# A change to a kernel

A Trainium2 kernel in Tile. Each change is traced through the code before it is run; then its result is given, and at the end why.

## The inputs

From the reference program:

~~~python
D_MODEL = 1024
BATCH = 1
SEQ = 1024
DEPTH = 1
D_RNN = 1024
N_LRU_BLOCKS = 16
LRU_BLOCK = D_RNN // N_LRU_BLOCKS
CONV_WIDTH = 4
LRU_C = 8.0
ATTN_GROUPS = ((128, 1), (512, 4), (2048, 16))
N_GROUPS = len(ATTN_GROUPS)
HEADS_PER_GROUP = 4
HEAD_DIM = 128
ATTN_WIDTH = N_GROUPS * HEADS_PER_GROUP * HEAD_DIM
ATTN_OUT_WIDTH = HEADS_PER_GROUP * HEAD_DIM
ROPE_DIM = HEAD_DIM // 4
ROPE_THETA = 500000.0
Q_BLOCK = 128
N_BRANCHES = 2
D_FF = ((8 * D_MODEL // 3 + 255) // 256) * 256
IN_WIDTH = 2 * D_RNN + 3 * ATTN_WIDTH + N_BRANCHES * D_MODEL
EPS = 1e-6
NEG = -1e30
kernel_name = "hawk_dilated_attn_hybrid_block"
_drawn_inputs = setup_inputs
def setup_inputs(seed: int = 0) -> dict:
    key = jax.random.key(seed)
    ks = jax.random.split(key, 24)
    f32 = jnp.float32
    def nrm(k, shape, fan_in):
        return jax.random.normal(k, shape, f32) * (fan_in ** -0.5)
    def gain(k):
        return 1.0 + 0.02 * jax.random.normal(k, (DEPTH, D_MODEL), f32)
    x = jax.random.normal(ks[0], (BATCH, SEQ, D_MODEL), f32)
    offset = jax.random.randint(ks[1], (BATCH, 1), 0, 4096, dtype=jnp.int32)
    positions = offset + jnp.arange(SEQ, dtype=jnp.int32)[None, :]
    u = jax.random.uniform(ks[2], (DEPTH, D_RNN), f32, 0.9, 0.999)
    a_base = u ** (1.0 / LRU_C)
    lru_lambda = jnp.log(a_base) - jnp.log1p(-a_base)
    return {
        "x": x,
        "positions": positions,
        "pre_mix_norm": gain(ks[3]),
        "w_in": nrm(ks[4], (DEPTH, D_MODEL, IN_WIDTH), D_MODEL),
        "conv_w": nrm(ks[5], (DEPTH, CONV_WIDTH, D_RNN), CONV_WIDTH),
        "conv_b": 0.01 * jax.random.normal(ks[6], (DEPTH, D_RNN), f32),
        "w_rg": nrm(ks[7], (DEPTH, N_LRU_BLOCKS, LRU_BLOCK, LRU_BLOCK), LRU_BLOCK),
        "b_rg": 0.01 * jax.random.normal(ks[8], (DEPTH, D_RNN), f32),
        "w_ig": nrm(ks[9], (DEPTH, N_LRU_BLOCKS, LRU_BLOCK, LRU_BLOCK), LRU_BLOCK),
        "b_ig": 0.01 * jax.random.normal(ks[10], (DEPTH, D_RNN), f32),
        "lru_lambda": lru_lambda,
        "w_lru_proj": nrm(ks[11], (DEPTH, D_RNN, D_MODEL), D_RNN),
        "w_attn_proj": nrm(ks[12], (DEPTH, ATTN_OUT_WIDTH, D_MODEL), ATTN_OUT_WIDTH),
        "w_out": nrm(ks[13], (DEPTH, D_MODEL, D_MODEL), D_MODEL),
        "post_mix_norm": gain(ks[14]),
        "pre_ffn_norm": gain(ks[15]),
        "w_ffn_gate": nrm(ks[16], (DEPTH, D_MODEL, D_FF), D_MODEL),
        "w_ffn_up": nrm(ks[17], (DEPTH, D_MODEL, D_FF), D_MODEL),
        "w_ffn_down": nrm(ks[18], (DEPTH, D_FF, D_MODEL), D_FF),
        "post_ffn_norm": gain(ks[19]),
    }
def setup_inputs(seed=0):
    import zlib
    import numpy as np
    out = dict(_drawn_inputs(seed))
    spreads = {}
    factors = {'b_rg': 8.0,
     'b_ig': 8.0,
     'post_mix_norm': 3.489,
     'pre_ffn_norm': 3.426,
     'post_ffn_norm': 4.918}
    for name, (base, spread) in spreads.items():
        noise = np.random.default_rng([zlib.crc32(name.encode()), seed]).standard_normal(out[name].shape)
        drawn = base * np.exp(spread * noise) if base else spread * noise
        out[name] = __import__('jax').numpy.asarray(drawn.astype(out[name].dtype))
    for name, factor in factors.items():
        out[name] = (out[name] * factor).astype(out[name].dtype)
    return out
~~~

## The kernel

This version passes the check below. Parts that the changes do not touch are left out, as marked.

~~~python
import math
from contextlib import ExitStack, contextmanager
import concourse.bass as bass
import concourse.tile as tile
from concourse import mybir
from concourse._compat import with_exitstack
F32 = mybir.dt.float32
F32R = mybir.dt.float32r
I32 = mybir.dt.int32
AF = mybir.ActivationFunctionType
OP = mybir.AluOpType
PSUM = bass.MemoryType.PSUM
DRAM = bass.MemoryType.DRAM
S = 1024
D = 1024
KT = D // 128
NT = S // 128
NH = 4
NG = 3
DFF = 2816
NF = DFF // 128
EPS = 1e-6
NEG = -1e30
LRU_C = 8.0
QSCALE = 128 ** -0.5
WARM = 16
PRE = 4
PRE1 = 2
W4 = 2
P1B = 2
HB = (0, 1, 10, 19)
STEPS = tuple((s.split()[0], int(s.split()[1])) for s in "s0 0,e0 2,s1 2,e1 3,st 3,s2 3,e2 5,w2 6,mg 5,w1 6,v0 7,m0 8,a0 8,a1 8,w0 10,a2 11,a3 12,a4 14,a5 14".split(","))
STEPS0 = tuple((s.split()[0], int(s.split()[1])) for s in "s0 -3,e0 -3,s1 -2,e1 -2,st 0,s2 -1,e2 -1,mg 1,w2 1,w1 1,m0 4,w0 5,v0 -1,a0 4,a1 4,a2 5,a3 8,a4 8,a5 8".split(","))
EP0 = 178
EARLYA = ((188, (-3,)),)
EARLYW = ((185, 0), (189, 1))
UT = 2
EARLYP = {6: (0,), 7: (1,)}
ORDER = [(s[0], int(s[1])) for s in "t6 h1 p2 p3 x5 h0 t7 x6 x4 h2 x7 h3".split()]
# ... lines 40 to 43 left out
V_CB, V_BR, V_BI, V_LAM, V_CW, V_GP, V_END = 0, 8, 16, 24, 32, 64, 72
C_ID, C_M, C_M2, C_INV, C_SGN, C_END = 0, 128, 384, 512, 513, 514
def two_pi_parts():
    import numpy as np
    c1 = np.floor(2 * np.pi * 2 ** 9) / 2 ** 9
    c2 = np.floor((2 * np.pi - c1) * 2 ** 22) / 2 ** 22
    c3 = 2 * np.pi - c1 - c2
    return float(c1), float(c2), float(c3)
@with_exitstack
def block(ctx, tc, a, out):
    nc = tc.nc
    V, A, G, T = nc.vector, nc.scalar, nc.gpsimd, nc.tensor
    const = ctx.enter_context(tc.tile_pool(name="const", bufs=1))
    sm = ctx.enter_context(tc.tile_pool(name="sm", bufs=2))
    wctx = ExitStack()
    wp = wctx.enter_context(tc.tile_pool(name="wp", bufs=3, reuse_waits="tile"))
    vctx = ExitStack()
    vp = vctx.enter_context(tc.tile_pool(name="vp", bufs=2, reuse_waits="tile"))
    xctx = ExitStack()
    xf = xctx.enter_context(tc.tile_pool(name="xf", bufs=1, reuse_waits="tile"))
    rctx = ExitStack()
    w0p = rctx.enter_context(tc.tile_pool(name="w0p", bufs=2, reuse_waits="tile"))
    sctx = ExitStack()
    sp = sctx.enter_context(tc.tile_pool(name="sp", bufs=1, reuse_waits="tile"))
    bp = None
    hctx = ExitStack()
    hp = hctx.enter_context(tc.tile_pool(name="hp", bufs=4, side="right", reuse_waits="tile"))
    pp = ctx.enter_context(tc.tile_pool(name="pp", bufs=8, space=PSUM))
    dp = ctx.enter_context(tc.tile_pool(name="dp", bufs=1, space=DRAM))
    def b4(name, dt=F32, shape=(128, 1024)):
        return bp.tile(list(shape), dt, name=name, tag="b4")
    def ps(name="ps"):
        return pp.tile([128, 512], F32, name=name, tag="ps")
    def f(t):
        return t.bitcast(F32)
    def split(src, hi, lo, he=None, le=None):
        if he is G:
            G.tensor_scalar(hi, src, 1.0, 0.0, op0=OP.mult, op1=OP.add)
        else:
            A.activation(hi, src, AF.Copy)
        (le or V).tensor_sub(lo, src, f(hi))
    last_ld = [None]
    def load(dst, src):
        if last_ld[0] is None:
            last_ld[0] = nc.sync.dma_start(dst, src)
        else:
            with tc.issue_after(last_ld[0].ins):
                last_ld[0] = nc.sync.dma_start(dst, src)
    def wraw(name="wraw", shape=(128, 1024)):
        return wp.tile(list(shape), F32, name=name, tag="wraw", bufs=2)
    def load_split(src, hi, lo, he=None, le=None, raw=None):
        raw = raw or wraw()
        load(raw, src)
        split(raw, hi, lo, he, le)
    def wunit(src, n=1024, he=None, le=None, raw=None):
        hi = wp.tile([128, n], F32R, name="whi", tag="whi")
        lo = wp.tile([128, n], F32R, name="wlo", tag="wlo")
        load_split(src, hi, lo, he, le, raw and raw("wr"))
        return hi, lo
    def h_tiles(name):
        ts = [hp.tile([128, 4, 1024], F32R, name=f"{name}{u}", tag="h16") for u in range(2)]
        return ts, [ts[k // 4][:, k % 4, :] for k in range(KT)]
    def mm3(o, terms, first=True, last=True):
        n = len(terms)
        for i, (lh, ll, rh, rl) in enumerate(terms):
            T.matmul(o, lh, rh, start=(first and i == 0), stop=False)
            T.matmul(o, lh, rl, start=False, stop=False)
            T.matmul(o, ll, rh, start=False, stop=(last and i == n - 1))
    def gain_bc(ap, name, eng=None, mk=None):
        t = (mk or b4)(name)
        (eng.dma_start if eng else load)(t, bass.AP(tensor=ap.tensor, offset=ap.offset, ap=[[0, 128], [1, D]]))
        return t
    warm = sm.tile([128, 1], F32, name="warm", bufs=1)
    V.memset(warm, 1.0)
    A.activation(warm, warm, AF.Sqrt)
    epsc = sp.tile([128, 1], F32, name="epsc")
    V.memset(epsc, EPS)
    gneg, gpos = (sp.tile([128, 8], F32, name=n) for n in ("gneg", "gpos"))
    wz = sp.tile([128, 640], F32R, name="wz")
    V.memset(f(wz), 0.0)
    ones = sp.tile([128, 128], F32, name="ones")
    V.memset(ones, 1.0)
    pw = ps("pw")
    def keep_warm(n):
        for i in range(n):
            T.matmul(pw, wz[:, 0:128], wz[:, 128:640], start=True, stop=True)
    keep_warm(WARM)
    A.dma_start(gpos, a["vecs"][:, V_GP:V_END])
    cst = const.tile([128, C_END], F32, name="cst")
    A.dma_start(cst, a["consts"])
    vec = const.tile([128, V_GP], F32, name="vec")
# ... lines 135 to 138 left out
    def vcol(base, i):
        return vec[:, base + i:base + i + 1]
    last_act = [None]
    last_dve = [None]
    last_rb = [None]
    def rstd_of(ss):
        v = sm.tile([128, 1], F32, name="rv", bufs=4)
        V.tensor_scalar(v, ss, 1.0 / D, EPS, op0=OP.mult, op1=OP.add)
        s = sm.tile([128, 1], F32, name="rs", bufs=4)
        last_act[0] = A.activation(s, v, AF.Sqrt)
        r = sm.tile([128, 1], F32, name="rr", bufs=4)
        V.reciprocal(r, s)
        q = sm.tile([128, 1], F32, name="rq", bufs=4)
        V.scalar_tensor_tensor(q, r, v, r, op0=OP.mult, op1=OP.mult)
        V.tensor_scalar(q, q, -0.5, 1.5, op0=OP.mult, op1=OP.add)
        o = sm.tile([128, 1], F32, name="ro", bufs=4)
        last_dve[0] = V.tensor_mul(o, r, q)
        return o
    def norm_rows(src, gain, xn=None):
        if xn is None:
            xn = b4("xn")
        ss = sm.tile([128, 1], F32, name="ss", bufs=4)
        A.activation(xn, src, AF.Square, accum_out=ss)
        V.scalar_tensor_tensor(xn, src, rstd_of(ss), gain, op0=OP.mult, op1=OP.mult)
        return xn
    def nat(t, g):
        if g == 0:
            return t
        if g == 1:
            return t.rearrange("p (n i r) -> p n r i", n=2, r=4)
        return t.rearrange("p (m j) -> p j m", j=8)
    def srt(t, g):
        if g == 0:
            return t
        if g == 1:
            return t.rearrange("p (n r i) -> p n r i", n=2, r=4)
        return t.rearrange("p (j m) -> p j m", j=8)
    def half_in(p, g):
        if g == 0:
            return p
        if g == 1:
            return p.rearrange("p (i r) -> p r i", r=4)
        return p.rearrange("p (m j) -> p j m", j=8)
    def half_out(t, g, u):
        if g < 2:
            v = t[:, 512 * u:512 * u + 512]
            return v if g == 0 else v.rearrange("p (r i) -> p r i", r=4)
        return t.rearrange("p (j m) -> p j m", j=8)[:, :, 64 * u:64 * u + 64]
    def w_terms(w, k_, xh, xl, u, base=0):
        wh, wl = w
        c = slice(512 * u, 512 * u + 512)
        return [(wh[:, base + 128 * k:base + 128 * k + 128], wl[:, base + 128 * k:base + 128 * k + 128],
                 xh[k][:, c], xl[k][:, c]) for k in range(k_)]
    class Quad:
        pool = up = X = None
        P1B, W4 = 2, 1
        NAMES = dict(P1="b11", P2="b21", P6="t2", P7="t3", P5="t1", P3="b22", P4="t4")
        w = None
        def __init__(self, src, out, start=None, done=None):
            self.src, self.out, self.start, self.done = src, out, start, done
        def unit(self, src, names):
            hi = wp.tile([128, 1024], F32R, name="whi", tag="whi")
            lo = wp.tile([128, 1024], F32R, name="wlo", tag="wlo")
            split(src, hi, lo)
            for s, n in enumerate(names):
                c = slice(512 * s, 512 * s + 512)
                self.w[n] = hi[:, c], lo[:, c]
        def raw(self, s, name=None):
            if name:
                raw = Quad.pool.tile([128, 1024], F32, name=name)
            else:
                raw = wp.tile([128, 1024], F32, name="wraw", tag="wraw", bufs=2)
            load(raw, self.src[s])
            return raw
        def pre(self, name=None):
            self.w = {}
            self.unit(self.raw(0, name), ("P1", "P2"))
        def prep(self):
            r0, r1 = self.raw(0), self.raw(1)
            lo_, hi_ = slice(0, 512), slice(512, 1024)
            sa = Quad.pool.tile([128, 1024], F32, name="sa")
            sb = Quad.pool.tile([128, 1024], F32, name="sb")
            G.tensor_add(sb[:, lo_], r1[:, lo_], r1[:, hi_])
            G.tensor_sub(sa[:, lo_], sb[:, lo_], r0[:, lo_])
            G.tensor_sub(sa[:, hi_], r0[:, lo_], r1[:, lo_])
            G.tensor_sub(sb[:, hi_], r0[:, hi_], sa[:, lo_])
            if self.w is None:
                self.w = {}
                self.unit(r0, ("P1", "P2"))
            self.unit(sa, ("P6", "P7"))
            self.unit(sb, ("P5", "P3"))
            h4 = Quad.pool.tile([128, 512], F32R, name="w4h", bufs=Quad.W4)
            l4 = Quad.pool.tile([128, 512], F32R, name="w4l")
            split(r1[:, hi_], h4, l4)
            self.w["P4"] = h4, l4
        def mm(self, p):
            bank = ps("pq")
            wh, wl = self.w[p]
            xh, xl = Quad.X[self.NAMES[p]]
            mm3(bank, [(wh[:, 128 * k:128 * k + 128], wl[:, 128 * k:128 * k + 128],
                        xh[:, k, :], xl[:, k, :]) for k in range(4)])
            return bank
        def start_mm(self):
            self.b = self.mm("P1"), self.mm("P2")
        def keep(self):
            self.p1 = Quad.pool.tile([128, 512], F32, name="p1", bufs=Quad.P1B)
            A.activation(self.p1, self.b[0], AF.Copy)
        def head(self):
            self.start_mm()
            self.keep()
        def first(self):
            if self.start:
                self.start()
            self.out(0, 0, self.b[1], self.p1)
        def body(self):
            def plus(bank, x):
                y = Quad.up.tile([128, 512], F32, name="uw", bufs=3)
                V.tensor_add(y, bank, x)
                return y
            u2 = plus(self.mm("P6"), self.p1)
            yield
            w = plus(self.mm("P5"), u2)
            yield
            self.out(0, 1, self.mm("P3"), w)
            yield
            bank = self.mm("P7")
            self.out(1, 1, bank, w)
            v = plus(bank, u2)
            yield
            self.out(1, 0, self.mm("P4"), v)
# ... lines 269 to 271 left out
    def run_quads(quads, pre, tick=None):
        quads[0].prep()
        for j in range(pre):
            quads[j].first()
        for j, q in enumerate(quads):
            if j + 1 < len(quads):
                quads[j + 1].prep()
            for _ in q.body():
                if tick:
                    tick()
            if pre <= j + 1 < len(quads):
                quads[j + 1].head()
                if tick:
                    tick()
                quads[j + 1].first()
                if tick:
                    tick()
    rtd = dp.tile([NG, 2, 16, S], F32, name="rtd")
    lv = const.tile([128, 6, 8], F32, name="lv")
# ... lines 291 to 297 left out
        V.tensor_scalar(s2, e, 2.0, None, op0=OP.add)
# ... lines 299 to 304 left out
        V.scalar_tensor_tensor(ac, ac, 1.0, s_, op0=OP.add, op1=OP.mult)
        V.scalar_tensor_tensor(c8, ac, 2.0, y, op0=OP.mult, op1=OP.add)
        V.tensor_scalar(c8, c8, LRU_C, None, op0=OP.mult)
        V.tensor_scalar(nc8, c8, -1.0, None, op0=OP.mult)
    VT = {}
    vd = dp.tile([2, NG, S, 256], F32, name="vd")
    def v_block(pr, g, u):
        if g == 0:
            return vd[pr, g, 512 * u:512 * u + 512].rearrange("(p t) n -> p t n", t=4)
        if g == 1:
            return vd[pr, g, 512 * u:512 * u + 512].rearrange("(i r) n -> i r n", r=4)
        return vd[pr, g].rearrange("(i r) n -> i r n", r=8)[:, 4 * u:4 * u + 4]
    hth, hTh = h_tiles("hth")
    htl, hTl = h_tiles("htl")
    LO, HI = slice(0, 512), slice(512, 1024)
    def xq(name, shape=(128, 1024)):
        return xf.tile(list(shape), F32, name=name, tag="x", bufs=10)
    X = [xq("x", (128, 2, 512)) for _ in range(10)]
    xt = dict(zip(((1, 2), (1, 3), (2, 0), (2, 1), (0, 0), (0, 1), (1, 0), (1, 1), (0, 2), (0, 3)), X))
    x2 = [xt[2, j] for j in range(2)]
    def pair(ts, j, h):
        return ts[j // 2][:, 2 * (j % 2):2 * (j % 2) + 2, 512 * h:512 * h + 512]
    def x_load(h, j):
        load(xt[h, j], a["xT"][256 * j:256 * j + 256, 512 * h:512 * h + 512].rearrange("(k p) n -> p k n", p=128))
    W0, R0, XN = [], [], []
    def w0_load(j):
        R0.append(wraw() if j < 2 else w0p.tile([128, 1024], F32, name="w0r", tag="w0r"))
        load(R0[j], a["w_v0"][j])
    def w0_split(j):
        if j < 3:
            hi = wp.tile([128, 1024], F32R, name="whi", tag="whi")
            lo = wp.tile([128, 1024], F32R, name="wlo", tag="wlo")
        else:
            hi = sp.tile([128, 1024], F32R, name="w0h")
            lo = sp.tile([128, 1024], F32R, name="w0l")
        for k, c in enumerate((LO, HI)):
            gk = gpos[:, 2 * j + k:2 * j + k + 1]
            G.tensor_scalar(hi[:, c], R0[j][:, c], gk, 1.0, op0=OP.mult, op1=OP.mult)
            last_dve[0] = V.scalar_tensor_tensor(lo[:, c], R0[j][:, c], gk, f(hi[:, c]), op0=OP.mult, op1=OP.subtract)
        W0.append([t.rearrange("p (k n) -> p k n", n=512) for t in (hi, lo)])
    def put(h, j):
        hi = pair(hth, j, h)
        last_act[0] = A.activation(hi, xt[h, j], AF.Copy)
        last_dve[0] = V.tensor_sub(pair(htl, j, h), xt[h, j], f(hi))
    def row_load(t):
        XN.append(sp.tile([128, 1024], F32, name="xn", bufs=4))
        load(XN[t], a["x"][128 * t:128 * t + 128, :])
    def squares(t, ss):
        sq = sp.tile([128, 1024], F32, name="sq")
        last_act[0] = A.activation(sq, XN[t], AF.Square, accum_out=ss[:, t % 4:t % 4 + 1])
    def rates(ss):
        s = sp.tile([128, 4], F32, name="rs4", bufs=2)
        last_act[0] = A.activation(s, ss, AF.Sqrt, bias=epsc, scale=1.0 / D)
        r = sp.tile([128, 4], F32, name="rr4", bufs=2)
        V.reciprocal(r, s)
        e = sp.tile([128, 4], F32, name="re4", bufs=2)
# ... lines 361 to 364 left out
        dg = sp.tile([128, 4, 128], F32, name="dg")
        for t in range(4):
            last_dve[0] = V.tensor_scalar(dg[:, t], ident, e[:, t:t + 1], None, op0=OP.mult)
        rb = ps("prb")
        last_rb[0] = T.matmul(rb, ones, dg.rearrange("p t n -> p (t n)"), start=True, stop=True)
        return r, rb
    def normed(h, j, rb):
        for k in range(2):
            x = xt[h, j][:, k]
            V.scalar_tensor_tensor(x, x, gneg[:, 2 * j + k:2 * j + k + 1], rb, op0=OP.mult, op1=OP.mult)
    def v0_mm(bk, h, j):
        def mm(k, t, i):
            c = slice(512 * h + 128 * t, 512 * h + 128 * t + 128)
            x, w = ((hTh, 0), (hTh, 1), (hTl, 0))[i]
            T.matmul(bk[t], x[k][:, c], W0[j][w][:, k % 2], start=(k == 0 and i == 0), stop=(k == KT - 1 and i == 2))
        if j == 0 and h == 0:
            for i in range(3):
                for k in range(2):
                    for t in range(4):
                        mm(k, t, i)
        else:
            for k in range(2 * j, 2 * j + 2):
                for t in range(4):
                    for i in range(3):
                        mm(k, t, i)
    def v0_out(bk, h, r):
        vs = sp.tile([128, 4, 512], F32, name="vs0")
        for t in range(4):
            A.activation(vs[:, t, :], bk[t], AF.Copy, scale=r[:, t:t + 1])
        for pr in range(2):
            G.dma_start(v_block(pr, 0, h), vs[:, :, 256 * pr:256 * pr + 256])
    def x_diffs(j):
        b11, b12, b21, b22 = (xt[h, 2 * u + j] for u in range(2) for h in range(2))
        V.tensor_sub(b11, b12, b11)
        V.tensor_sub(x2[j], b22, b11)
        V.tensor_sub(b21, b21, x2[j])
        V.tensor_sub(b12, b22, b12)
# ... lines 402 to 414 left out
    ss = [sp.tile([128, 4], F32, name=f"ss{h}") for h in range(2)]
    for j in range(4):
        if j == 0:
            w0_split(j)
            with tc.issue_after(last_dve[0].ins):
                put(0, j)
        else:
            with tc.issue_after(last_dve[0].ins):
                put(0, j)
                w0_split(j)
        if j < 3:
            v0_mm(bk0, 0, j)
    for t in range(4):
        squares(t, ss[0])
    r0, rb = rates(ss[0])
    with tc.issue_after(last_rb[0].ins):
        v0_mm(bk0, 0, 3)
    for j in range(2):
# ... lines 433 to 441 left out
    v0_mm(bk1, 1, 0)
    r1, rb = rates(ss[1])
    with tc.issue_after(last_act[0].ins):
        v0_out(bk0, 0, r0)
    with tc.issue_after(last_rb[0].ins):
        v0_mm(bk1, 1, 1)
    v0_mm(bk1, 1, 2)
    v0_mm(bk1, 1, 3)
    with tc.issue_after(last_dve[0].ins):
        for j in range(4):
            normed(1, j, rb)
        for j in range(4):
            put(0, j)
    v0_out(bk1, 1, r1)
    sctx.close()
    tctx = ExitStack()
    tp = tctx.enter_context(tc.tile_pool(name="tp1", bufs=1, side="right", reuse_waits="tile"))
    X1 = {n: [tp.tile([128, 4, 512], F32R, name=f"{n}{s}1") for s in "hl"] for n in ("t1", "t3", "t4")}
    X1["b11"] = hth[0][:, :, LO], htl[0][:, :, LO]
    X1["t2"] = hth[0][:, :, HI], htl[0][:, :, HI]
    X1["b21"] = hth[1][:, :, LO], htl[1][:, :, LO]
    X1["b22"] = hth[1][:, :, HI], htl[1][:, :, HI]
    def x_split(n, src):
        for j in range(2):
            c = slice(2 * j, 2 * j + 2)
            A.activation(X1[n][0][:, c], src[j], AF.Copy)
            V.tensor_sub(X1[n][1][:, c], src[j], f(X1[n][0][:, c]))
    def x_sums(t, fl, x2c, X, names):
        c0 = slice(128 * t - 512, 128 * t - 384)
        c1 = slice(128 * t, 128 * t + 128)
        b11, b12 = fl[0][:, :, c0], fl[0][:, :, c1]
        b21, b22 = fl[1][:, :, c0], fl[1][:, :, c1]
        def put(n, src):
            if n in names:
                hi, lo = X[n][0][:, :, c0], X[n][1][:, :, c0]
                A.activation(hi, src, AF.Copy)
                V.tensor_sub(lo, src, f(hi))
        def diff(o, p, q):
            G.tensor_sub(o, p, q)
            return o
        put("t1", diff(b11, b12, b11))
        put("t2", diff(x2c, b22, b11))
        put("t4", diff(b21, b21, x2c))
        put("t3", diff(b12, b22, b12))
        put("b22", b22)
    def rope_tables():
        whole = [xq("rot") for _ in range(3)]
        pos_i, ang, nn, nh, tmp = (whole[i // 2][:, 384 * (i % 2):384 * (i % 2) + 384] for i in range(5))
        pos_i = pos_i.bitcast(I32)
        pos = a["positions"]
        A.dma_start(pos_i.rearrange("p (g n) -> p g n", g=NG),
                    bass.AP(tensor=pos.tensor, offset=pos.offset, ap=[[384, 8], [0, 16], [1, 384]]))
        V.tensor_copy(ang, pos_i)
        c1, c2, c3 = two_pi_parts()
        MAGIC = 1.5 * 2 ** 23
        V.tensor_scalar(ang, ang, cst[:, C_INV:C_INV + 1], None, op0=OP.mult)
        V.tensor_scalar(nn, ang, 1.0 / (2 * math.pi), MAGIC, op0=OP.mult, op1=OP.add)
        V.tensor_scalar(nn, nn, -MAGIC, None, op0=OP.add)
        V.tensor_scalar(nh, nn, 2.0 ** -11, MAGIC, op0=OP.mult, op1=OP.add)
        V.tensor_scalar(nh, nh, -MAGIC, 2.0 ** 11, op0=OP.add, op1=OP.mult)
        V.tensor_sub(tmp, nn, nh)
        for cc, parts in ((c1, (nh, tmp)), (c2, (nh, tmp)), (c3, (nn,))):
            for part in parts:
                V.scalar_tensor_tensor(ang, part, -cc, ang, op0=OP.mult, op1=OP.add)
        V.tensor_scalar(ang, ang, -math.pi, math.pi, op0=OP.max, op1=OP.min)
        V.scalar_tensor_tensor(tmp, ang, -1.0, ang, op0=OP.mult, op1=OP.min)
        V.tensor_scalar(tmp, tmp, math.pi / 2, None, op0=OP.add)
        A.activation(nn, ang, AF.Sin)
        A.activation(nh, tmp, AF.Sin)
        for s, src in ((0, nh), (1, nn)):
            for g in range(NG):
                G.dma_start(rtd[g, s].rearrange("f (b n) -> b f n", b=8), src[:, 128 * g:128 * g + 128])
    def v_mm(w, n):
        wh, wl = (t.rearrange("p (k n) -> p k n", n=256) for t in w)
        xh, xl = X1[n]
        bk = [ps("pv") for _ in range(2)]
        for q in range(4):
            mm3(bk[q // 2][:, 256 * (q % 2):256 * (q % 2) + 256],
                [(xh[:, k, 128 * q:128 * q + 128], xl[:, k, 128 * q:128 * q + 128], wh[:, k, :], wl[:, k, :])
                     for k in range(4)])
        return bk
    def v_split(src):
        hi = wp.tile([128, 1024], F32R, name="whi", tag="whi")
        lo = wp.tile([128, 1024], F32R, name="wlo", tag="wlo")
        A.activation(hi, src, AF.Copy)
        last_dve[0] = V.tensor_sub(lo, src, f(hi))
        return hi, lo
    def v_start(g):
        return [v_mm(wunit(a["w_v"][0, g - 1, u]), n) for u, n in enumerate(("b11", "b21"))]
    def v_raw(g):
        r = [None] * 5
        for n in (2, 3, 0, 4, 1):
            if g == 1:
                r[n] = xq("vr")
            elif n in (2, 3):
                r[n] = w0p.tile([128, 1024], F32, name="vr", tag="w0r")
            elif n == 1:
                r[n] = xq("vr")
            else:
                r[n] = wraw()
            if n < 4:
                load(r[n], a["w_v"][n // 2, g - 1, n % 2])
        return r
    def v_sums(r):
        a11, a12, a21, a22, s3 = r
        V.tensor_sub(s3, a11, a21)
        V.tensor_add(a21, a21, a22)
        V.tensor_sub(a11, a21, a11)
        last_dve[0] = V.tensor_sub(a12, a12, a11)
    def v_quad(g, b, nxt, r, late=()):
        def add2(name, bk, x, y=None):
            if y is None:
                y = xq(name)
            for n, c in enumerate((LO, HI)):
                V.tensor_add(y[:, c], bk[n], x[:, c])
            return y
        def out(pr, u, bk, x):
            t = vp.tile([128, 4, 256], F32, name="vs")
            add2(None, bk, x, t.rearrange("p q n -> p (q n)"))
            G.dma_start(vd[pr, g, 512 * u:512 * u + 512].rearrange("(q p) n -> p q n", p=128), t)
        a11, a12, a21, a22, s3 = r
        p1 = xq("vp1")
        for n, c in enumerate((LO, HI)):
            A.activation(p1[:, c], b[0][n], AF.Copy)
        out(0, 0, b[1], p1)
        late = list(late)
        def split_and(src):
            w = v_split(src)
            if late:
                late.pop(0)()
            return w
        u2 = add2("vu", v_mm(split_and(a11), "t2"), p1)
        w = add2("vw", v_mm(split_and(a21), "t1"), u2)
        out(0, 1, v_mm(split_and(a12), "b22"), w)
        bk = v_mm(v_split(s3), "t3")
        out(1, 1, bk, w)
        v = add2("vw", bk, u2)
        b2 = v_mm(v_split(a22), "t4")
        if nxt:
            nb = v_start(nxt)
        out(1, 0, b2, v)
        return nb if nxt else None
    b = v_start(2)
    r = v_raw(2)
    v_sums(r)
    x_diffs(0)
    x_diffs(1)
    x_split("t2", x2)
    put(1, 2)
    put(1, 3)
    def x_late(n, x):
        def go():
            with tc.issue_after(last_dve[0].ins):
                x_split(n, x)
        return go
    b = v_quad(2, b, 1, r, (x_late("t1", [xt[0, 0], xt[0, 1]]), x_late("t3", [xt[1, 0], xt[1, 1]]),
                            x_late("t4", [xt[0, 2], xt[0, 3]])))
    r = v_raw(1)
    v_sums(r)
    v_quad(1, b, None, r)
    rope_tables()
    kinds = {n: dp.tile([8, 128, S], F32, name=n + "d") for n in ("xr", "gr", "gl", "ga")}
    qkd = dp.tile([NG, NH, 2, 128, S], F32, name="qkd")
    ld = dp.tile([8, 128, S], F32, name="ld")
    def proj(w0, w1, fn, dst, g=0):
        def start():
            q.fb = [op1.tile([128, 1024], F32, name="fb", bufs=3) for _ in range(2)]
        def out(n, u, bank, add):
            t = q.fb[n]
            o = half_out(t, g, u)
            V.tensor_add(o, half_in(bank, g), half_in(add, g))
            if fn is not None:
                A.activation(o, o, fn)
        def done():
            for n in range(2):
                G.dma_start(dst[n], q.fb[n])
        q = Quad((w0, w1), out, start, done)
        return q
    def wpair(name, fn, i):
        k = {"xr": "w_xr", "gr": "w_gr", "gl": "w_g", "ga": "w_g"}[name]
        b = 2 * i + (8 if name == "ga" else 0)
        return proj(a[k][b], a[k][b + 1], fn, kinds[name][2 * i:2 * i + 2])
    q1 = []
    for i in range(4):
        q1 += [wpair("gr", AF.Gelu_apprx_tanh, i), wpair("xr", None, i)]
    for g in range(NG):
        for h in range(NH):
            q1.append(proj(a["w_q"][4 * g + h], a["w_k"][4 * g + h], None, qkd[g, h], g))
    for n in ("gl", "ga"):
        q1 += [wpair(n, AF.Sigmoid, i) for i in range(4)]
    Quad.X = X1
    def b2(name, dt=F32, shape=(128, 512)):
        return lp.tile(list(shape), dt, name=name, tag="b2")
    LW = {}
# ... lines 636 to 656 left out
    def lru_b(cb, u):
# ... lines 658 to 666 left out
        A.activation(at_, r, AF.Exp, scale=nc8[:, cb:cb + 1])
        A.activation(r, r, AF.Tanh, scale=c8[:, cb:cb + 1])
        A.activation(a2, at_, AF.Square)
        V.scalar_tensor_tensor(a2, a2, 1.0, r, op0=OP.add, op1=OP.mult)
# ... lines 671 to 677 left out
        V.tensor_tensor_scan(i, at_, i, 0.0, op0=OP.mult, op1=OP.add)
        if u == 0:
            c = LW[cb, "c"] = sm.tile([128, 1], F32, name="carry", bufs=4)
# ... lines 681 to 683 left out
    RT = {}
    def rotate_load(g, u):
        c = slice(512 * u, 512 * u + 512)
        t = RT[g, u] = [b2(n) for n in ("rq1", "rq2", "rcs", "rsn")]
        for i in range(2):
            load(t[i], qkd[g, :, :, 16 * i:16 * i + 16, c].rearrange("h s p n -> (h s) p n"))
        for i in range(2):
            load(t[2 + i], rtd[g, i, :, c].unsqueeze(0).broadcast_to([8, 16, 512]))
    def rotate(g, u):
        t1, t2, cs, sn = RT.pop((g, u))
        m1, m2 = b2("rm1"), b2("rm2")
        V.tensor_mul(m1, t2, sn)
        V.tensor_mul(m2, t1, sn)
        V.tensor_mul(t1, t1, cs)
        V.tensor_mul(t2, t2, cs)
        V.tensor_sub(t1, t1, m1)
        V.tensor_add(t2, t2, m2)
        c = slice(512 * u, 512 * u + 512)
        for i, t in enumerate((t1, t2)):
            G.dma_start(qkd[g, :, :, 16 * i:16 * i + 16, c].rearrange("h s p n -> (h s) p n"), t)
    def late_rates():
        with tc.issue_after(last_dve[0].ins):
            decay_rates()
# ... lines 707 to 715 left out
    clock = [0]
    def tick():
        clock[0] += 1
        for fn, args in todo.pop(clock[0], ()):
            fn(*args)
# ... lines 721 to 728 left out
    ap = actx.enter_context(tc.tile_pool(name="ap", bufs=2, reuse_waits="tile"))
    lp = lctx.enter_context(tc.tile_pool(name="lp", bufs=B2, reuse_waits="tile"))
    op1 = fctx.enter_context(tc.tile_pool(name="op1", bufs=1, side="right", reuse_waits="tile"))
    Quad.pool = Quad.up = fctx.enter_context(tc.tile_pool(name="qp", bufs=1, side="right", reuse_waits="tile"))
    QK = {}
    ep = None
    def fetch_qk(h, g):
        if (h, g) not in QK and h < NH:
            QK[h, g] = [ebuf("qk") for _ in range(2)]
            for s in range(2):
                load(QK[h, g][s], qkd[g, h, s])
    def ebuf(name):
        return ep.tile([128, 1024], F32, name=name, tag="e")
    PB = {}
    ST = {}
    def has_prev(g, tt):
        return (g == 0 and tt > 0) or (g == 1 and tt >= 4)
    def scores(h, g, i):
        fetch_qk(h, g)
        q, k = QK[h, g]
        if h not in ST:
            ST[h] = {"J": ap.tile([128, 2, 3, 8], F32, name="J")}
        if i == 0:
            ST[h]["mx", g] = ap.tile([128, 8], F32, name="mx", bufs=3)
            ST[h]["pb", g] = {}
        mx = ST[h]["mx", g]
        W = 128 if g == 2 else 256
# ... lines 756 to 782 left out
    def expo(h, g):
        J = ST[h]["J"]
        if g == 2:
            nm, dn = J[:, 0, 2, :], J[:, 1, 2, :]
        else:
            st = ap.tile([128, 2, 8], F32, name=f"st{g}")
# ... lines 789 to 801 left out
    def stats0(h):
        J = ST[h]["J"]
        p = ps("ptr")
        T.transpose(p[0:16, 0:128], ST[h][0].rearrange("p s t -> p (s t)"), ident)
        rw = ap.tile([16, 128], F32, name="rw", bufs=1)
        A.activation(rw, p[0:16, 0:128], AF.Copy)
        for s in range(2):
            A.dma_start(J[:, s, 0, :], rw[8 * s:8 * s + 8, :])
    def merge(h):
        J = ST[h]["J"]
        nM = ap.tile([128, 8], F32, name="nM")
        V.tensor_tensor(nM, J[:, 0, 0, :], J[:, 0, 1, :], op=OP.min)
        V.tensor_tensor(nM, nM, J[:, 0, 2, :], op=OP.min)
        e = ap.tile([128, 3, 8], F32, name="je")
        V.tensor_sub(e, nM[:, None, :].to_broadcast([128, 3, 8]), J[:, 0])
        A.activation(e, e, AF.Exp)
        w = ap.tile([128, 3, 8], F32, name="jw")
        V.tensor_mul(w, e, J[:, 1])
        z = ap.tile([128, 8], F32, name="jz")
# ... lines 821 to 824 left out
        rw = ap.tile([8, 128], F32, name="rwc", bufs=1)
        G.dma_start(rw, e[:, 0, :])
        c1 = ap.tile([128, 8], F32, name="cw1")
# ... lines 828 to 831 left out
    def merge0(h):
        p = ps("ptr")
        T.transpose(p[:, 0:8], ST[h]["c"][0], ident[0:8, 0:8])
        c0 = ap.tile([128, 8], F32, name="cw0")
        A.activation(c0, p[:, 0:8], AF.Copy)
        ST[h]["c"][0] = c0
    OT = {}
    def weigh(h, g):
        for tt in range(8):
            pbt = PB[h, g, tt]
            if g < 2 and not has_prev(g, tt):
                pbt = pbt[:, 128:]
            G.tensor_scalar(pbt, pbt, ST[h]["c"][g][:, tt:tt + 1], 1.0, op0=OP.mult, op1=OP.mult)
    def values(pr, g, u):
        if (pr, g, u) not in VT:
            VT[pr, g, u] = rbuf("vt", "r0" if g == 2 or (g == 1 and u) else "r2").rearrange("p (t n) -> p t n", n=256)
            load(VT[pr, g, u], v_block(pr, g, u))
        return VT[pr, g, u]
    def attend(h):
# ... lines 851 to 863 left out
        late = None
        for job in jobs + [None]:
            if job is not None:
# ... lines 867 to 871 left out
                pts = ptp.tile([128, 512], F32, name="pts")
# ... lines 873 to 896 left out
    def at(c, fn, *args):
        plan.setdefault(c, []).append((fn, args))
    def run(gen, n):
        for _ in range(n):
            next(gen, None)
    def after(c):
        for fn, args in plan.pop(c, ()):
            fn(*args)
    for h in range(NH):
        g = attend(h)
        steps = dict(
            s0=[(scores, h, 0, i) for i in range(4)] + [(fetch_qk, h, 1)], e0=[(expo, h, 0)],
            s1=[(scores, h, 1, i) for i in range(4)] + [(fetch_qk, h, 2)], e1=[(expo, h, 1)],
            st=[(stats0, h)], s2=[(scores, h, 2, i) for i in range(2)] + [(fetch_qk, h + 1, 0)],
            e2=[(expo, h, 2)], mg=[(merge, h)], w2=[(weigh, h, 2)], w1=[(weigh, h, 1)],
            m0=[(merge0, h)], w0=[(weigh, h, 0)], v0=[(values, h // 2, u, v) for u in (2, 1, 0) for v in range(2)])
        for n in range(6):
            steps[f"a{n}"] = [(run, g, 2 if n < 5 else 4)]
        for n, t in STEPS if h else STEPS0:
            for fn, *args in steps[n]:
                at(t + HB[h], fn, *args)
    for j in range(PRE1):
        q1[j].keep()
    def open_ep():
        nonlocal ep
        lctx.close()
        ep = ectx.enter_context(tc.tile_pool(name="ep", bufs=6, reuse_waits="tile"))
    todo.setdefault(EP0, []).append((open_ep, ()))
    YL = {}
    def yl_weights(nb):
        YL[nb] = wunit(a["w_lp"][nb])
# ... lines 928 to 931 left out
    run_quads(q1, PRE1, tick)
# ... lines 933 to 937 left out
    bp = bctx.enter_context(tc.tile_pool(name="bp", bufs=B4, reuse_waits="tile"))
    ptp = bctx.enter_context(tc.tile_pool(name="ptp", bufs=3, reuse_waits="tile"))
    hctx = ExitStack()
    rp = hctx.enter_context(tc.tile_pool(name="rp", bufs=1, side="right", reuse_waits="tile"))
    def rbuf(name, tag, dt=F32):
        return rp.tile([128, 1024], dt, name=name, tag=tag, bufs=4)
    lraw = [rbuf("lraw", "r0") for _ in range(4)]
    lTh = [rbuf("lTh", "r1", F32R) for _ in range(4)]
    lraw += [rbuf("lraw", "r2") for _ in range(4)]
    lTl = [rbuf("lTl", "r3", F32R) for _ in range(4)]
    lTh += [b4("lTh", F32R) for _ in range(4)]
    lTl += [b4("lTl", F32R) for _ in range(4)]
    m1d = dp.tile([KT, 128, S], F32, name="m1d")
    mixd = dp.tile([KT, 128, S], F32, name="mixd")
    x1d = dp.tile([S, D], F32, name="x1d")
    def yl_fetch(nb):
        if nb < KT:
            if nb not in YL:
                YL[nb] = wunit(a["w_lp"][nb])
            YL[nb] = YL[nb], b4("mix")
            load(YL[nb][1], kinds["gl"][nb])
    def yl_chain(nb, u, half):
        w, mx = YL[nb]
        c = slice(512 * u, 512 * u + 512)
        if half == 0:
            YL["p"] = ps("py")
        py = YL["p"]
        mm3(py, w_terms(w, KT, lTh, lTl, u)[4 * half:4 * half + 4], half == 0, half == 1)
        if half:
            V.tensor_mul(mx[:, c], py, mx[:, c])
            if u:
                G.dma_start(m1d[nb], mx)
# ... lines 970 to 999 left out
            py = ps("py")
# ... lines 1001 to 1008 left out
    xp_ = right.enter_context(tc.tile_pool(name="xp_", bufs=1, side="right", reuse_waits="tile"))
    XB = {n: [xp_.tile([128, 4, 512], F32R, name=f"{n}{s}") for s in "hl"] for n in ("b11", "b21")}
    h2ctx = ExitStack()
    h2p = h2ctx.enter_context(tc.tile_pool(name="h2p", bufs=1, side="right", reuse_waits="tile"))
    h2f = [h2p.tile([128, 4, 1024], F32, name=f"h2f{u}") for u in range(2)]
    wo = []
    G0 = 2
    def post_norm(bk, gain, resid, dst=None):
        y = b4("y")
        s2 = sm.tile([128, 2], F32, name="ss2", bufs=4)
        for n in range(2):
            A.activation(y[:, 512 * n:512 * n + 512], bk[n], AF.Square, accum_out=s2[:, n:n + 1])
        ss = sm.tile([128, 1], F32, name="ss", bufs=4)
# ... lines 1022 to 1032 left out
    XN = {}
    def e_post(t, bk):
        xt = ebuf("xt2")
        load(xt, a["x"][128 * t:128 * t + 128, :])
        y = post_norm(bk, gpm, xt)
        G.dma_start(x1d[128 * t:128 * t + 128, :], y)
        xn = None
        if t >= NT - 2:
            xn = wp.tile([128, 1024], F32, name="xnw", tag=("whi", "wlo")[t % 2])
        XN[t] = norm_rows(y, gpre, xn)
# ... lines 1043 to 1056 left out
    def mix_split(src, shape):
        hi = wp.tile(shape, F32R, name="mhi", tag="whi")
        lo = wp.tile(shape, F32R, name="mlo", tag="wlo")
        load_split(src, hi, lo, raw=wraw("mraw", shape))
        return hi, lo
    FO = {}
    def hidden(i):
        def start():
            FO[i] = op.tile([128, 4, 512], F32, name="fo", bufs=2)
        def gate(n, u, bank, add):
            g = FO[i][:, 2 * n + u, :]
            V.tensor_add(g, bank, add)
            A.activation(g, g, AF.Silu)
        def up(n, u, bank, add):
            g = FO[i][:, 2 * n + u, :]
            ut = op.tile([128, 512], F32, name="ut", bufs=UT)
            V.tensor_add(ut, bank, add)
            G.tensor_mul(g, g, ut)
        def sums():
            g = FO[i]
            s = op.tile([128, 3, 512], F32, name="fs", bufs=1)
            G.tensor_add(s[:, 0], g[:, 1], g[:, 3])
            G.tensor_sub(g[:, 1], g[:, 0], g[:, 1])
            G.tensor_sub(s[:, 1], s[:, 0], g[:, 0])
            G.tensor_sub(s[:, 2], g[:, 2], s[:, 1])
            G.dma_start(fd[i, :, 0:4], g)
            G.dma_start(fd[i, :, 4:7], s)
# ... lines 1084 to 1086 left out
    quads = [q for i in range(NF // 2) for q in hidden(i)]
    def pre(j):
        quads[j].pre((None, None, None, None)[j])
    banks = {t: [ps("pe"), ps("pe")] for t in range(G0)}
# ... lines 1091 to 1103 left out
    def mix_tile(t):
        return mix_split(mixd[:, :, 128 * t:128 * t + 128].rearrange("k p n -> p k n"), [128, KT, 128])
    nxt = [mix_tile(G0), mix_tile(G0 + 1)]
# ... lines 1107 to 1126 left out
    tp = left.enter_context(tc.tile_pool(name="tp", bufs=1, reuse_waits="tile"))
    fp = left.enter_context(tc.tile_pool(name="fp", bufs=1, reuse_waits="tile"))
    for n in ("t2", "t3", "t1", "b22", "t4"):
        XB[n] = [tp.tile([128, 4, 512], F32R, name=f"{n}{s}") for s in "hl"]
    Quad.pool, Quad.X, Quad.P1B, Quad.W4 = fp, XB, PRE, 2
    fd = dp.tile([NF // 2, 128, 7, 512], F32, name="fd")
    def x_cols(t):
        x2 = fp.tile([128, 512], F32, name="x2", bufs=2).rearrange("p (k n) -> p k n", k=4)
        x_sums(t, h2f, x2, XB, XB)
# ... lines 1136 to 1139 left out
    op = octx.enter_context(tc.tile_pool(name="op", bufs=1, side="right", reuse_waits="tile"))
    Quad.up = op
    run_quads(quads, PRE)
    LAST = 2
    LOOK = 2
    EARLY = 1
    NP = NF // 2
    GROUPS = [(0,)] + [(i, i + 1) for i in range(1, NP, 2)]
    def down(bk, t, i, w):
        ts = slice(128 * t, 128 * t + 128)
        ah, al, bh, bl = w
        o = bk[t]
        T.matmul(o, ah[:, ts], bh, start=(i == 0), stop=False)
        T.matmul(o, ah[:, ts], bl, start=False, stop=False)
        T.matmul(o, al[:, ts], bh, start=False, stop=(i == NP - 1))
    def four():
        return [ps("pd") for _ in range(4)]
    banks = four()
    for i in range(EARLY):
        raw = wp.tile([128, 1024], F32, name="wraw", tag="wraw", bufs=2)
        load(raw[:, LO], fd[i, :, 0])
        load(raw[:, HI], a["w_dn"][256 * i:256 * i + 128, LO])
        hi = wp.tile([128, 1024], F32R, name="whi", tag="whi")
        lo = wp.tile([128, 1024], F32R, name="wlo", tag="wlo")
# ... lines 1164 to 1170 left out
    yp = ctx.enter_context(tc.tile_pool(name="yp", bufs=1, reuse_waits="tile"))
    gl = ctx.enter_context(tc.tile_pool(name="gl", bufs=1, reuse_waits="tile"))
    ys = [[yp.tile([128, 1024], F32, name=f"y{u}{t}") for t in range(4)] for u in range(2)]
    gpf = yp.tile([128, 1024], F32, name="gpf")
    ya, yb = ys
    W = {}
    def w_down(g, odd, c):
        n = len(GROUPS[g])
        if (g, odd) not in W:
            W[g, odd] = gl.tile([128, n, 1024], F32, name="wd", tag=("we", "wo")[odd], bufs=len(GROUPS))
        r = 256 * GROUPS[g][0]
        load(W[g, odd][:, :, c], a["w_dn"][r:r + 256 * n, c].rearrange("(g o p) c -> o p g c", o=2, p=128)[odd])
    def fop(src, name, n):
        hi = gl.tile([128, n, 512], F32R, name=name + "h", tag=name + "h", bufs=LOOK + 1)
        lo = gl.tile([128, n, 512], F32R, name=name + "l", tag=name + "l", bufs=LOOK + 1)
        split(src, hi, lo)
        return hi, lo
    def operands(p, g):
        i, n = GROUPS[g][0], len(GROUPS[g])
        ar = gl.tile([128, n, 512], F32, name="ar", tag="ar", bufs=2)
# ... lines 1191 to 1209 left out
    def square(y, n):
        c = slice(512 * n, 512 * n + 512)
        q = gl.tile([128, 512], F32, name="sq", tag="sq", bufs=2)
        A.activation(q, y[:, c], AF.Square, accum_out=SS[id(y)][:, n:n + 1])
    def gained(u, t, n):
        c, co = (slice(512 * k, 512 * k + 512) for k in (n, n ^ u))
        G.tensor_mul(ys[u][t][:, c], ys[u][t][:, c], gpf[:, co])
    def scale(u, t):
        s2 = SS[id(ys[u][t])]
        ss = sm.tile([128, 1], F32, name="ss", bufs=4)
        V.tensor_add(ss, s2[:, 0:1], s2[:, 1:2])
        RS[u, t] = rstd_of(ss)
    def finish(u, t):
        y = ys[u][t]
        tk = slice(512 * u + 128 * t, 512 * u + 128 * t + 128)
        xt = x1r.pop(0)
        r = RS[u, t]
        for n in range(2):
            c = slice(512 * n, 512 * n + 512)
            co = slice(512 * (n ^ u), 512 * (n ^ u) + 512)
            V.scalar_tensor_tensor(y[:, c], y[:, c], r, xt[:, co], op0=OP.mult, op1=OP.add)
            (nc.sync, A)[n].dma_start(out[tk, co], y[:, c])
    x1r = []
    def load_x1(q):
        x = gl.tile([128, 2, 1024], F32, name="x1r", tag="we", bufs=len(GROUPS))
        load(x, x1d[256 * q:256 * q + 256, :].rearrange("(g p) c -> p g c", p=128))
        x1r.extend(x[:, k] for k in range(2))
    SS, RS = {}, {}
    for y in ya + yb:
        SS[id(y)] = yp.tile([128, 2], F32, name="ssg", bufs=8)
# ... lines 1240 to 1264 left out
    BLOCK = {"P1": 0, "P2": 2, "P3": 6, "P6": 5, "P7": 1, "P5": 4, "P4": 3}
    steps = [(p, g) for p in BLOCK for g in range(EARLY if p == "P1" else 0, len(GROUPS))]
    ops = {}
    def fetch(n):
        if n < len(steps):
            ops[steps[n]] = operands(*steps[n])
# ... lines 1271 to 1300 left out
def _lay_out(i):
# ... lines 1302 to 1304 left out
    def nblocks(w):
        k, n = w.shape
        return np.ascontiguousarray(
            w.reshape(k // 128, 128, n // 128, 128).transpose(2, 1, 0, 3).reshape(n // 128, 128, k))
    def cols(v):
        return v.reshape(8, 128).T
    def token_orders(p):
        g1 = p.reshape(2, 128, 4).transpose(0, 2, 1)
        g2 = p.reshape(128, 8).T
        return np.ascontiguousarray(np.stack([v.reshape(8, 128) for v in (p, g1, g2)], axis=1))
# ... lines 1315 to 1352 left out
    c[:, C_INV] = np.tile(inv, 8)
    c[:, C_SGN] = np.tile(np.repeat(np.array([-1.0, 1.0], f32), 16), 4)
    o["consts"] = c
    return o
def INV_FREQ(np):
    return np.array([1, 0.440366596, 0.193922743, 0.0853971019, 0.0376060307, 0.0165604409, 0.00729266461, 0.00321144611, 0.00141421356, 0.000622772437, 0.000274248188, 0.000120769735, 5.31829573e-05, 2.34199997e-05, 1.03133852e-05, 4.54167048e-06], np.float32)
def kernel(**inputs):
# ... lines 1360 to 1366 left out
    for name, v in _lay_out(inputs).items():
        arrays[f"in_{name}"] = v
        args[name] = nc.dram_tensor(f"in_{name}", v.shape, _mybir.dt.from_np(v.dtype), kind="ExternalInput").ap()
    out = nc.dram_tensor("out", (S, D), _mybir.dt.float32, kind="ExternalOutput").ap()
# ... lines 1371 to 1375 left out
~~~

## The check

Each version is built for the chip and then run in the instruction-level simulator with its race detector on. The run must end, and the outputs must be finite and agree with the reference within bounds. A version can fail by a data race, a semaphore race, a deadlock, NaN or inf, wrong values, a read of memory that it has not written, or a refusal by the build. The simulator fills memory that was never written with NaN and refuses most reads of bytes that still belong to an earlier tile. Tile gives a tile its slot at its first write; tiles of one tag take their slots in the order in which the code first writes them, while other ready work may be reordered; a deadlock over slots is found when the kernel is built.

## Change 1, to the kernel above

~~~diff
--- before.py
+++ after.py
@@ -213,15 +213,16 @@
         def pre(self, name=None):
             self.w = {}
             self.unit(self.raw(0, name), ("P1", "P2"))
-        def prep(self):
+        def prep(self, first=None):
             r0, r1 = self.raw(0), self.raw(1)
             lo_, hi_ = slice(0, 512), slice(512, 1024)
             sa = Quad.pool.tile([128, 1024], F32, name="sa")
             sb = Quad.pool.tile([128, 1024], F32, name="sb")
-            G.tensor_add(sb[:, lo_], r1[:, lo_], r1[:, hi_])
-            G.tensor_sub(sa[:, lo_], sb[:, lo_], r0[:, lo_])
-            G.tensor_sub(sa[:, hi_], r0[:, lo_], r1[:, lo_])
-            G.tensor_sub(sb[:, hi_], r0[:, hi_], sa[:, lo_])
+            E = first or G
+            E.tensor_add(sb[:, lo_], r1[:, lo_], r1[:, hi_])
+            E.tensor_sub(sa[:, lo_], sb[:, lo_], r0[:, lo_])
+            E.tensor_sub(sa[:, hi_], r0[:, lo_], r1[:, lo_])
+            E.tensor_sub(sb[:, hi_], r0[:, hi_], sa[:, lo_])
             if self.w is None:
                 self.w = {}
                 self.unit(r0, ("P1", "P2"))
@@ -269,8 +270,8 @@
             if self.done:
                 self.done()
             yield
-    def run_quads(quads, pre, tick=None):
-        quads[0].prep()
+    def run_quads(quads, pre, tick=None, first=None):
+        quads[0].prep(first)
         for j in range(pre):
             quads[j].first()
         for j, q in enumerate(quads):
@@ -320,7 +321,7 @@
     def xq(name, shape=(128, 1024)):
         return xf.tile(list(shape), F32, name=name, tag="x", bufs=10)
     X = [xq("x", (128, 2, 512)) for _ in range(10)]
-    xt = dict(zip(((1, 2), (1, 3), (2, 0), (2, 1), (0, 0), (0, 1), (1, 0), (1, 1), (0, 2), (0, 3)), X))
+    xt = dict(zip(((0, 0), (0, 1), (1, 2), (1, 3), (2, 0), (2, 1), (1, 0), (1, 1), (0, 2), (0, 3)), X))
     x2 = [xt[2, j] for j in range(2)]
     def pair(ts, j, h):
         return ts[j // 2][:, 2 * (j % 2):2 * (j % 2) + 2, 512 * h:512 * h + 512]
@@ -393,12 +394,11 @@
             A.activation(vs[:, t, :], bk[t], AF.Copy, scale=r[:, t:t + 1])
         for pr in range(2):
             G.dma_start(v_block(pr, 0, h), vs[:, :, 256 * pr:256 * pr + 256])
-    def x_diffs(j):
-        b11, b12, b21, b22 = (xt[h, 2 * u + j] for u in range(2) for h in range(2))
-        V.tensor_sub(b11, b12, b11)
-        V.tensor_sub(x2[j], b22, b11)
-        V.tensor_sub(b21, b21, x2[j])
-        V.tensor_sub(b12, b22, b12)
+    def x_diff(n):
+        for j in range(2):
+            b11, b12, b21, b22 = (xt[h, 2 * u + j] for u in range(2) for h in range(2))
+            o, p, q = dict(t1=(b11, b12, b11), t2=(x2[j], b22, b11), t4=(b21, b21, x2[j]), t3=(b12, b22, b12))[n]
+            last_dve[0] = V.tensor_sub(o, p, q)
     for j in range(4):
         x_load(0, j)
         w0_load(j)
@@ -465,7 +465,7 @@
         for j in range(2):
             c = slice(2 * j, 2 * j + 2)
             A.activation(X1[n][0][:, c], src[j], AF.Copy)
-            V.tensor_sub(X1[n][1][:, c], src[j], f(X1[n][0][:, c]))
+            last_dve[0] = V.tensor_sub(X1[n][1][:, c], src[j], f(X1[n][0][:, c]))
     def x_sums(t, fl, x2c, X, names):
         c0 = slice(128 * t - 512, 128 * t - 384)
         c1 = slice(128 * t, 128 * t + 128)
@@ -510,7 +510,7 @@
         A.activation(nh, tmp, AF.Sin)
         for s, src in ((0, nh), (1, nn)):
             for g in range(NG):
-                G.dma_start(rtd[g, s].rearrange("f (b n) -> b f n", b=8), src[:, 128 * g:128 * g + 128])
+                (A if s else nc.sync).dma_start(rtd[g, s].rearrange("f (b n) -> b f n", b=8), src[:, 128 * g:128 * g + 128])
     def v_mm(w, n):
         wh, wl = (t.rearrange("p (k n) -> p k n", n=256) for t in w)
         xh, xl = X1[n]
@@ -530,7 +530,7 @@
         return [v_mm(wunit(a["w_v"][0, g - 1, u]), n) for u, n in enumerate(("b11", "b21"))]
     def v_raw(g):
         r = [None] * 5
-        for n in (2, 3, 0, 4, 1):
+        for n in (2, 0, 3, 4, 1):
             if g == 1:
                 r[n] = xq("vr")
             elif n in (2, 3):
@@ -546,9 +546,10 @@
         a11, a12, a21, a22, s3 = r
         V.tensor_sub(s3, a11, a21)
         V.tensor_add(a21, a21, a22)
-        V.tensor_sub(a11, a21, a11)
-        last_dve[0] = V.tensor_sub(a12, a12, a11)
-    def v_quad(g, b, nxt, r, late=()):
+        last_dve[0] = V.tensor_sub(a11, a21, a11)
+    def v_sum4(r):
+        V.tensor_sub(r[1], r[1], r[0])
+    def v_quad(g, b, nxt, r, late=(), w1=None):
         def add2(name, bk, x, y=None):
             if y is None:
                 y = xq(name)
@@ -570,7 +571,7 @@
             if late:
                 late.pop(0)()
             return w
-        u2 = add2("vu", v_mm(split_and(a11), "t2"), p1)
+        u2 = add2("vu", v_mm(w1 or split_and(a11), "t2"), p1)
         w = add2("vw", v_mm(split_and(a21), "t1"), u2)
         out(0, 1, v_mm(split_and(a12), "b22"), w)
         bk = v_mm(v_split(s3), "t3")
@@ -583,21 +584,32 @@
         return nb if nxt else None
     b = v_start(2)
     r = v_raw(2)
-    v_sums(r)
-    x_diffs(0)
-    x_diffs(1)
-    x_split("t2", x2)
-    put(1, 2)
-    put(1, 3)
-    def x_late(n, x):
-        def go():
-            with tc.issue_after(last_dve[0].ins):
-                x_split(n, x)
-        return go
-    b = v_quad(2, b, 1, r, (x_late("t1", [xt[0, 0], xt[0, 1]]), x_late("t3", [xt[1, 0], xt[1, 1]]),
-                            x_late("t4", [xt[0, 2], xt[0, 3]])))
+    x_diff("t1")
+    x_diff("t2")
+    with tc.issue_after(last_dve[0].ins):
+        v_sums(r)
+    with tc.issue_after(last_dve[0].ins):
+        x_split("t2", x2)
+    with tc.issue_after(last_dve[0].ins):
+        w1 = v_split(r[0])
+    with tc.issue_after(last_dve[0].ins):
+        x_split("t1", [xt[0, 0], xt[0, 1]])
+        put(1, 2)
+        x_diff("t3")
+        put(1, 3)
+    def late_t3():
+        with tc.issue_after(last_dve[0].ins):
+            v_sum4(r2)
+            x_split("t3", [xt[1, 0], xt[1, 1]])
+    def late_t4():
+        with tc.issue_after(last_dve[0].ins):
+            x_diff("t4")
+            x_split("t4", [xt[0, 2], xt[0, 3]])
+    r2 = r
+    b = v_quad(2, b, 1, r, (late_t3, late_t4), w1)
     r = v_raw(1)
     v_sums(r)
+    v_sum4(r)
     v_quad(1, b, None, r)
     rope_tables()
     kinds = {n: dp.tile([8, 128, S], F32, name=n + "d") for n in ("xr", "gr", "gl", "ga")}
@@ -929,7 +941,7 @@
         todo.setdefault(c, []).append((yl_weights, (nb,)))
     for n, (fn, args) in enumerate(EARLYA):
         todo.setdefault(fn, []).append((after, args))
-    run_quads(q1, PRE1, tick)
+    run_quads(q1, PRE1, tick, V)
     assert not todo
     fctx.close()
     tctx.close()
~~~

### Trace

1. The diff, hunk by hunk.
   - `prep(self, first=None)`: the four sums into `sa`, `sb` run on `E = first or G`.
   - `run_quads(..., first=None)` hands `first` to `quads[0].prep`.
   - `xt`: the ten tiles of `X` (pool `xf`, tag "x", `bufs=10`) get keys in another order.
   - `x_diffs(j)` becomes `x_diff(n)`, one difference for j = 0, 1, setting `last_dve`.
   - `x_split` records `last_dve`.
   - `rope_tables`: the `rtd` stores move from GpSimd to sync and scalar queues.
   - `v_raw`: order (2, 0, 3, 4, 1), tags "w0r", "wraw", "x".
   - `v_sums` loses its last difference to `v_sum4`; `v_quad` takes `w1`.
   - The driver of group 2 is rewritten with `issue_after` blocks.
   - `run_quads(q1, PRE1, tick, V)`.

2. `prep` with `E = V`. Operands are fp32 SBUF tiles `r0`, `r1`, `sa`, `sb`, legal for VectorE. `sa[:, lo_]` is written before `sb[:, hi_]` reads it. Callers without the argument keep `G`. These accesses are tracked by Tile, which emits the waits. Closed.

3. Are the differences the same values? The comprehension gives b11 = `xt[0,j]`, b12 = `xt[1,j]`, b21 = `xt[0,2+j]`, b22 = `xt[1,2+j]`. The old order was t1, t2, t4, t3. The new one is t1, t2, t3, t4. Only t3 writes b12, and t4 reads b21 and `x2`. t1 reads b12 before t3 overwrites it. b22 is never overwritten, so `put(1, 2)` and `put(1, 3)` still see it. Values agree.

4. Are the weight sums the same? `v_sums` leaves a11 = a21 + a22 − a11, and `v_sum4` sets a12 −= a11 on the new a11. For g = 2, `late_t3` runs after `v_split(a21)`, so before `split_and(a12)` reads a12. For g = 1, `v_sum4(r)` stands before `v_quad`. The tuple `w1` is truthy, so `w1 or split_and(a11)` takes it and pops nothing. Correct.

5. Is each operand of `X1` ready in code order? "t2" and "t1" are split before `v_quad`, and "b22" comes from the two `put` calls. "t3" is split by the first pop, before `v_mm(v_split(s3), "t3")`. "t4" is split by the second pop, before `v_mm(v_split(a22), "t4")`. Every read has its writer ahead of it.

6. `rtd` stores: SP and ACT may issue plain DMAs by the Trainium skill's DMA page. Each store has its own slice of `rtd`, and the later `load` from `rtd` is ordered through Tile's tracking. No hazard here.

7. Smaller tags. "w0r" has two slots: `r[2]` and `r[3]` follow `R0[2]` and `R0[3]`, which are finished by `w0_split`. "wraw" has two: `r[0]` and `r[4]` follow the two raws of `v_start(2)`, freed by their splits. "whi" has three: W0's 0, 1, 2, then two units of `v_start(2)`, then `w1`, which waits only for `v0_mm(..., 2)` on TensorE. None of these waits points into the new vector chain.

8. Tag "x" needs care, with ten slots. A slot is given at the first write, in the code's order of writes, so the reordered dict does not by itself hand `X[0]`'s place to anyone. First writes: the printed `x_load(0, j)` loop writes `xt[0, 0..3]`. The `xt[1, 0..3]` loads lie in lines left out, but `put(1, 2)` and `normed(1, j, rb)` require them: eight tiles. The only printed writer of `xt[2, j]` is the t2 difference.

9. Next, `v_raw(2)` runs before any difference. With n = 1 it calls `xq("vr")` and `load(r[n], ...)`: ninth tile first written. Then `x_diff("t2")` writes `x2[0]`, the tenth, and `x2[1]`, the eleventh. The question is which of the ten can be free for `x2[1]`.

10. Did the earlier code have the same count? Yes: `v_raw(2)`, then `x_diffs(0)`, `x_diffs(1)`, so `x2[1]` was eleventh there too. But `put(1, 2)` stood outside any `issue_after`. `xt[1, 2]` is b22 of j = 0 only, so after `x_diffs(0)` its last reader was `put(1, 2)`. That was ready work and could be moved ahead, freeing one slot. That resolves how the former code built.

11. Now the same release in the new code. After `x_diff("t2")`, `last_dve` is the very write of `x2[1]`. The block of `v_sums` queues its VectorE work behind it. `x_split("t2")` is queued behind `v_sums`, `v_split(r[0])` behind that, and the block holding `put(1, 2)` behind that split's subtraction. `put` ends with `V.tensor_sub(pair(htl, j, h), xt[h, j], ...)`, a VectorE read of `xt[1, 2]`. It now cannot issue before `x2[1]` has been written.

12. The other holders, one by one:
   - `xt[0, 0]`: read by `x_split("t1")`, in the same chained block.
   - `xt[0, 1]`: read by the t2 write of j = 1 itself.
   - `xt[1, 0]`, `xt[1, 1]`: read by `x_diff("t3")` in the chained block, then by `late_t3`.
   - `xt[1, 3]`: read by t2 of j = 1 and by `put(1, 3)`, chained.
   - `xt[0, 2]`, `xt[0, 3]`: held until `late_t4`.
   - `x2[0]`: read by chained `x_split("t2")` and by t4.
   - `vr`: read by `v_sum4(r2)` in `late_t3`, chained.

   All ten are released only by VectorE instructions behind the write that needs a slot. The edges apply to VectorE alone, but each tile has a VectorE reader behind the chain or in the waiting write.

13. Could `vr` step aside, giving both `x2` tiles slots first? Tiles of one tag are first written in the code's order, so `vr` precedes them. Were slots instead taken by the order of the `xq` calls, `vr` would follow `X[0]` = `xt[0, 0]`, freed by `x_split("t1")`, and no cycle would arise. The dict order suits that reading. The first-write rule does not support it.

14. Weighing. Arithmetic, operand readiness and queue moves all hold. The cycle is: `x2[1]` waits for a slot of tag "x", and every release waits, by `issue_after`, for `x2[1]`'s write. It holds on every schedule, given that the unprinted loads write only `xt[0..1, *]`. The forecast is a slot deadlock, which the build would report. The remaining doubt is the allocation order of step 13 and the unprinted lines.

Verdict before the run: it deadlocks (chance of passing: 33 in 100).

### Result

The version deadlocked.

~~~text
DeadlockException: Deadlock detected!
Tile x_129 (needed by I-629, InstTensorTensor from kernel.py::401) is waiting for a slot of tag 'x' (without tag= or offset=, a tile's tag is its name) of pool 'xf' (bufs=10); all of that tag's slots are held by vr_624, x_124, x_125, x_126, x_127, x_128, x_130, x_131, x_132, x_133.
If the tiles on a line above must be live at the same time, raise bufs= for their tag or give some of them another tag.
  line 1383, in kernel: with _tile.TileContext(nc) as tc:
~~~

## Trying a fix

Steps 9 to 12 found it: `x_129` is `xt[2, 1]`, I-629 its t2 write; `vr_624` and nine `X` tiles hold the ten slots of 'x'. Both `x2` tiles must be written before `vr`, which only `v_sum4(r2)` needs, so the two differences go before `v_raw(2)`.

~~~diff
--- before.py
+++ after.py
@@ -584,7 +584,7 @@
         return nb if nxt else None
     b = v_start(2)
-    r = v_raw(2)
     x_diff("t1")
     x_diff("t2")
+    r = v_raw(2)
     with tc.issue_after(last_dve[0].ins):
         v_sums(r)
~~~

The `x2` tiles become ninth and tenth and need no release. `vr` is eleventh and waits for `x_split("t1")`, which needs only loads queued ahead of it. That split and the block's end free four slots, enough for `vr`, `vp1`, `vu` and the first `vw`; `late_t3` frees two more. The remaining risk is a second fault in the moved stores or in left-out lines. Chance of passing: 85 in 100.

The patched version passed the check.

The run confirms that the slot deadlock is gone; the patched version was not run on a chip. The patch cures the fault. It gives up the early load of `vr`, which now waits for a slot. That the `x2` tiles "must be written before `vr`" is too strong: a slot released by work outside the chain would also do. Nor does "only `v_sum4(r2)`" need `vr`: `split_and(a12)` reads it too. By the same rule, moving only the load of `vr` below `x_diff("t2")` should mend it too; that was not run.

## Why change 1 failed

The rule that decides is that tiles of one tag get their slots at their first writes, in the order in which the code writes them. It is stated with the check.

Before the change `put(1, 2)` stood outside any `issue_after`. The first `issue_after` of that part that holds back VectorE work, in `x_late`, hung on the subtraction of `v_split(a11)`, not on an `x2[1]` write, so a slot could come free. The change orders a reader of every holder behind that write.

On a chip. The build stops while the instructions are being ordered, so no program exists and nothing reaches a chip.

The trace in hindsight. The forecast of a deadlock was right. Steps 9, 11 and 12 decided it, and they hold. Step 13's doubt is settled: `vr` held a slot while `x2[1]` waited, so the order of the `xq` calls does not rule. Step 8 inferred the `xt[1, j]` loads from left-out lines; the message's holders bear it out. Step 9's order of `vr` before the t2 difference is what the patched version turns round.

To carry over. When a change adds `issue_after` behind an instruction that first writes a tile of a full tag, list every holder of that tag and look for one whose last readers are neither that write itself nor ordered behind it. If there is none, the slots deadlock.
